# A change to a kernel

A Trainium2 kernel in Tile. Each change is traced through the code before it is run; then its result is given, and at the end why.

## The inputs

From the reference program:

~~~python
D_MODEL = 1024
BATCH = 1
SEQ = 256
DEPTH = 2
D_MIX = D_MODEL
D_CONV = D_MIX // 4
D_POOL = D_MIX // 4
D_ATTN = D_MIX // 2
N_HEADS = 4
HEAD_DIM = D_ATTN // (2 * N_HEADS)
V_DIM = 2 * HEAD_DIM
CONV_WIDTH = 31
POOL_WINDOWS = (2, 4, 8, 16)
N_POOL_GROUPS = len(POOL_WINDOWS)
POOL_GROUP_DIM = D_POOL // N_POOL_GROUPS
D_FF = 256 * ((8 * D_MODEL // 3 + 255) // 256)
D_IN = 2 * D_CONV + D_POOL + 3 * D_ATTN
Q_BLOCK = 128
NORM_EPS = 1e-6
CHUNK = 64
N_MIXERS = 2
N_A_LAYERS = (DEPTH + 1) // 2
N_B_LAYERS = DEPTH // 2
N_VRES = max(N_B_LAYERS - 1, 0)
PLE_DIM = 256
D_FF_2 = 2816
RMS_EPS = 1e-6
GMLP_BLOCK = 128
GMLP_WIDTH = 2 * D_MODEL
GMLP_GROUPS = 8
GMLP_GROUP_DIM = GMLP_WIDTH // GMLP_GROUPS
LN_EPS = 1e-5
RWKV_HEAD_DIM = 64
RWKV_HEADS = D_MODEL // RWKV_HEAD_DIM
DECAY_LORA = 64
AAA_LORA = 64
MV_LORA = 32
GATE_LORA = 160
GN_EPS = 64e-5
_drawn_inputs = setup_inputs
def setup_inputs(seed=0):
    out = dict(first_inputs(seed))
    for name, value in second_inputs(seed + 1).items():
        if name != "x":
            out[name + "_2"] = value
    return out
def setup_inputs(seed=0):
    import zlib
    import numpy as np
    out = dict(_drawn_inputs(seed))
    spreads = {}
    factors = {'conv_ln_gain': 4.245,
     'conv_ln_bias': 4.334,
     'q_norm': 3.16,
     'k_norm': 3.124,
     'attn_subln': 3.007,
     'ffn2_norm': 3.793,
     'a_b_in_2': 2.797,
     'b_k_k_2': 64.0,
     'b_a0_2': 2.678}
    for name, (base, spread) in spreads.items():
        noise = np.random.default_rng([zlib.crc32(name.encode()), seed]).standard_normal(out[name].shape)
        drawn = base * np.exp(spread * noise) if base else spread * noise
        out[name] = __import__('jax').numpy.asarray(drawn.astype(out[name].dtype))
    for name, factor in factors.items():
        out[name] = (out[name] * factor).astype(out[name].dtype)
    return out
~~~

## The kernel

This version passes the check below. Parts that the changes do not touch are left out, as marked.

~~~python
import math
from contextlib import ExitStack
import numpy as np
import concourse.bass as bass
import concourse.tile as tile
from concourse import mybir
from concourse.masks import make_identity
from concourse._compat import with_exitstack
F32 = mybir.dt.float32
F32R = mybir.dt.float32r
BF16 = mybir.dt.bfloat16
AF = mybir.ActivationFunctionType
# ... lines 13 to 82 left out
class Stream:
# ... lines 84 to 89 left out
    def _load(self, i):
# ... lines 91 to 99 left out
        for h in range(2):
# ... lines 101 to 104 left out
            nc.scalar.activation(hi, r, AF.Copy)
# ... lines 106 to 122 left out
class Net:
# ... lines 124 to 163 left out
    def rsq(self, out, ss, n, eps, post=None):
# ... lines 165 to 168 left out
        if post is None:
            g.tensor_tensor(out, ms, self.mhalf[:, :w], ALU.pow)
        else:
            r = self.sp.tile([P, 8], F32, tag="ms", name="msr", bufs=8)[:, :w]
            g.tensor_tensor(r, ms, self.mhalf[:, :w], ALU.pow)
            g.tensor_scalar(out, r, post, None, ALU.mult)
# ... lines 175 to 193 left out
    def xpose(self, t, gain):
# ... lines 195 to 198 left out
        ts = slice(t * P, t * P + P)
        with self.tc.high_priority():
            pts = []
            for hb in range(2):
                pt = self.ps([P, 4, P], f"xT{t}{hb}")
                for c in range(4):
                    k = hb * 4 + c
                    nc.tensor.transpose(pt[:, c, :], self.x[:, t, k * P:k * P + P], self.ident)
                pts.append(pt)
            for hb in range(2):
                for c in range(4):
                    k = hb * 4 + c
                    nc.scalar.activation(self.XH[:, k, ts], pts[hb][:, c, :], AF.Copy, scale=self.v(gain, k))
# ... lines 212 to 217 left out
    def split(self, hi, lo, src):
        self.nc.scalar.activation(hi, src, AF.Copy)
# ... lines 220 to 240 left out
class FFN(Phase):
    def __init__(self, net, gate, up, down, gain, post=None, rms=None):
        self.gate, self.up, self.down, self.gain, self.post, self.rms = gate, up, down, gain, post, rms
        super().__init__(net)
    def plan(self):
# ... lines 246 to 250 left out
        for j in range(5):
            self.bg[j] = [W.add(*colblock(self.gate, b * 512, j * 512)) for b in range(2)]
            self.bu[j] = [W.add(*colblock(self.up, b * 512, j * 512)) for b in range(2)]
# ... lines 254 to 256 left out
        self.bg[5] = [
            W.add((r(0), self.gate[b * 512:b * 512 + 512, 2560:2816].rearrange("(c p) n -> p c n", p=P)),
                  (r(256), self.up[b * 512:b * 512 + 512, 2560:2816].rearrange("(c p) n -> p c n", p=P)))
# ... lines 260 to 262 left out
    def proj(self, ps, blocks, t):
        n = self.net
        mm = n.nc.tensor.matmul
        ts = slice(t * P, t * P + P)
# ... lines 267 to 275 left out
    def run(self, mid):
        n = self.net
        nc, tc, W = n.nc, n.tc, n.W
        with tc.tile_pool(name="ffn", bufs=2) as fp:
# ... lines 280 to 283 left out
            if self.post is not None or self.rms is not None:
                gB = n.bcast(self.post if self.post is not None else self.rms, D, "gB", bufs=1)
# ... lines 286 to 297 left out
            def trans(j, t):
# ... lines 299 to 301 left out
                pt = n.ps([P, 4, P], f"hT{j}_{t}")
                with tc.high_priority():
                    for c in range(w):
                        nc.tensor.transpose(pt[:, c, :], hh[j, t][:, c * P:c * P + P], n.ident)
                    ts = slice(t * P, t * P + P)
                    n.split(gT[j][0][:, :w, ts], gT[j][1][:, :w, ts], pt[:, :w, :])
            def down(j, t, ks=range(4)):
                ts = slice(t * P, t * P + P)
# ... lines 310 to 318 left out
            for j in range(5):
                def gate(t):
                    ps = n.ps([P, 512], f"g{j}_{t}")
                    self.proj(ps, self.bg[j], t)
                    silu(j, t, ps)
                def up(t):
# ... lines 325 to 327 left out
                if j == 0:
                    gate(0)
                    up(0)
                    self.start(1)
                    gate(1)
                    up(1)
                else:
                    gate(0)
                    gate(1)
                    trans(j - 1, 0)
                    trans(j - 1, 1)
                    up(0)
                    up(1)
# ... lines 341 to 365 left out
    def finish(self, t, gB):
        n = self.net
        nc, tc = n.nc, n.tc
        with tc.high_priority():
# ... lines 370 to 375 left out
            if self.post is not None:
# ... lines 377 to 381 left out
class MixA(Phase):
# ... lines 383 to 398 left out
    def run(self, mid):
# ... lines 400 to 402 left out
        with tc.tile_pool(name="mixA", bufs=1) as mp:
# ... lines 404 to 409 left out
            up = mp.tile([P, 2, S + 16], F32, name="up")
# ... lines 411 to 422 left out
            nc.gpsimd.memset(up, 0.0)
# ... lines 424 to 445 left out
            def qkT(which, t, qn):
                with tc.high_priority():
                    pt = n.ps([P, 4, P], f"{which}T{t}")
                    for h in range(4):
                        nc.tensor.transpose(pt[:, h, :], qn[:, h // 2, 2 * (h % 2):2 * (h % 2) + 2, :].rearrange("p a b -> p (a b)"), n.ident)
                    ts = slice(t * P, t * P + P)
                    if which == "k":
                        nc.scalar.activation(kT[:, :, ts], pt, AF.Copy, scale=n.v(f"kg{l}"))
                    else:
                        nc.scalar.activation(qT[0][:, :, ts], pt, AF.Copy, scale=n.v(f"qg{l}", 0))
                        nc.vector.tensor_scalar(qT[1][:, :, ts], pt, n.v(f"qg{l}", 1), None, ALU.mult)
            qp = [n.ps([P, 512], f"q{t}") for t in range(2)]
            self.proj(qp[0], self.bq, 0)
            qn0 = qk("q", 0, qp[0])
            self.start(1)
            self.proj(qp[1], self.bq, 1)
            qn1 = qk("q", 1, qp[1])
# ... lines 463 to 481 left out
            nc.scalar.activation(rB.rearrange("p (a b) -> p a b", a=2), rp, AF.Copy)
# ... lines 483 to 501 left out
            def conv(m):
                for _ in range(m):
                    next(taps, None)
# ... lines 505 to 510 left out
            for t in range(2):
                vp = n.ps([P, 512], f"v{t}")
                self.proj(vp, self.bv, t)
                nc.scalar.activation(vt[:, t, :], vp, AF.Copy, scale=rs[:, t:t + 1])
# ... lines 515 to 524 left out
            def pool_win():
                U = up[:, :, 8:8 + S]
# ... lines 527 to 533 left out
                add(s2[:, :, 1:N], up[:, :, 0:N - 1], up[:, :, 1:N])
# ... lines 535 to 537 left out
                for g, src in enumerate((s2[:, 0], s4[:, 0], s8, s16)):
                    hp = slice((g % 2) * 64, (g % 2) * 64 + 64)
# ... lines 540 to 544 left out
            def s_a(t, h):
                sc = n.ps([P, 2, S], f"sc{t}{h}")
                for c in range(2):
                    nc.tensor.matmul(sc[:, c, :], identb, alibi[:, h, t, :], start=True, stop=False)
                    nc.tensor.matmul(sc[:, c, :], qT[c][:, h, t * P:t * P + P], kT[:, h, :], start=False, stop=True)
                with tc.high_priority():
                    mx = n.small(2, "mx")
                    nc.vector.tensor_reduce(out=mx, in_=sc, axis=AX.X, op=ALU.max, negate=True)
                    pr = work("pr")[:, :, :S]
                    z = n.small(2, "z")
                    for c in range(2):
                        nc.scalar.activation(pr[:, c, :], sc[:, c, :], AF.Exp, bias=mx[:, c:c + 1],
# ... lines 557 to 565 left out
            def s_b(t, h):
                a = st[t, h]
                pt = n.ps([P, 2, P], f"aT{t}{h}")
                for k in range(2):
                    nc.tensor.transpose(pt[:, k, :], a[:, k * P:k * P + P], n.ident)
                aT = mp.tile([P, 2, P], F32, tag="aT", name="aT", bufs=2)
                with tc.high_priority():
                    nc.scalar.activation(aT, pt, AF.Copy)
                st[t, h] = aT
            def s_c(t, h):
# ... lines 576 to 579 left out
                with tc.high_priority():
                    ss = n.sumsq(o, "oss")
                    r = n.small(1, "ors")
                    n.rsq(r, ss, P, EPS, post=1.0 - (0.8 - 0.6 * math.exp(-0.3 * l)))
                    on = mp.tile([P, P], F32, tag="on", name="on", bufs=2)
                    nc.scalar.activation(on, o, AF.Copy, scale=r)
                st[t, h] = on
            def s_d(t, h):
                pt = n.ps([P, P], f"oT{t}{h}")
                nc.tensor.transpose(pt, st[t, h], n.ident)
                ts = slice(t * P, t * P + P)
                with tc.high_priority():
                    g = n.v(f"subln{l}")
                    hi = YH[:, 4 + h, ts]
                    nc.scalar.activation(hi, pt, AF.Copy, scale=g)
                    nc.vector.scalar_tensor_tensor(YL[:, 4 + h, ts], pt, g, hi.bitcast(F32), ALU.mult, ALU.subtract)
            ac = {}
            def outp(t, ks):
                if t not in ac:
                    ac[t] = [n.acc([P, 512], f"y{t}{h}") for h in range(2)]
                ts = slice(t * P, t * P + P)
# ... lines 601 to 630 left out
            def poolw():
# ... lines 632 to 634 left out
                for c in range(2):
                    g = n.v(f"pool_s{l}", c)
                    hi = YH[:, 2 + c, :]
                    nc.scalar.activation(hi, po[:, c, :], AF.Copy, scale=g)
# ... lines 639 to 699 left out
class Gmlp(Phase):
# ... lines 701 to 714 left out
    def run(self, mid):
# ... lines 716 to 718 left out
        with tc.tile_pool(name="gmlp", bufs=2) as fp:
# ... lines 720 to 740 left out
            with tc.high_priority():
                for t in range(2):
# ... lines 743 to 746 left out
                    for c in range(4):
                        vs = vv[:, t, c * 512:c * 512 + 512]
                        nc.vector.scalar_tensor_tensor(vs, vs, mv[:, 0:1], gv[c], ALU.subtract, ALU.mult)
                        nc.scalar.activation(vs, vs, AF.Copy, scale=r)
# ... lines 751 to 760 left out
            def trans(j, t):
                if t == 0:
                    gT[j] = [fp.tile([P, 4, S], F32R, tag=f"gT{s}", name=f"gT{s}_{j}") for s in "hl"]
                pt = n.ps([P, 4, P], f"hT{j}_{t}")
                with tc.high_priority():
                    for c in range(4):
                        nc.tensor.transpose(pt[:, c, :], uu[j, t][:, c * P:c * P + P], n.ident)
                    ts = slice(t * P, t * P + P)
                    n.split(gT[j][0][:, :, ts], gT[j][1][:, :, ts], pt)
            def down(j, t):
                ts = slice(t * P, t * P + P)
# ... lines 772 to 779 left out
            for j in range(4):
                bB = n.bcast(A["a_b_in_2"][0, j * 512:j * 512 + 512], 512, "bB", pool=fp)
                up = [n.ps([P, 512], f"u{j}_{t}") for t in range(2)]
                for t in range(2):
                    self.proj(up[t], self.bu[j], t)
                    uu[j, t] = fp.tile([P, 512], F32, tag="uu", name=f"uu{j}_{t}", bufs=4)
                    gelu(uu[j, t], up[t], t, bB)
# ... lines 787 to 802 left out
class Ple(Phase):
# ... lines 804 to 824 left out
    def project(self, t, alloc):
        n = self.net
        ts = slice(t * P, t * P + P)
# ... lines 828 to 851 left out
class Rwkv(Phase):
# ... lines 853 to 867 left out
    def start(self, t):
# ... lines 869 to 877 left out
        ts = slice(t * P, t * P + P)
        with n.tc.high_priority():
# ... lines 880 to 886 left out
            for h in range(2):
                for c in range(4):
                    k = h * 4 + c
                    if h == t:
                        nc.scalar.activation(hT[:, k, ts], pts[h][:, c, :], AF.Copy, scale=n.v(self.gain, k))
                    else:
                        nc.vector.tensor_scalar(hT[:, k, ts], pts[h][:, c, :], n.v(self.gain, k), None, ALU.mult)
            for h in range(2):
                ks = slice(h * 4, h * 4 + 4)
# ... lines 896 to 900 left out
    def run(self, mid):
        with self.net.tc.tile_pool(name="rwkv", bufs=self.SLOTS) as mp:
            self._run(mid, mp)
    def _run(self, mid, mp):
# ... lines 905 to 939 left out
        act(E, e24, AF.Copy)
        identb = one([P], "identb", BF16)
        act(identb, n.ident, AF.Copy)
# ... lines 943 to 973 left out
        def k_sq(h, banks):
            for b in range(2):
                for m in range(2):
# ... lines 977 to 982 left out
                    if m == 1:
                        act(kr[h][:, b * 2:b * 2 + 2, :], banks[b], AF.Copy)
# ... lines 985 to 997 left out
        def k_kk(h, b16):
# ... lines 999 to 1002 left out
            with tc.high_priority():
                act(rnT.rearrange("p (a b) -> p a b", a=2), rtp, AF.Copy)
# ... lines 1005 to 1016 left out
        def lora_wa():
            lps = n.ps([P, S], "lora")
            for j, i in ((0, 3), (1, 4)):
                js = slice(j * 64, j * 64 + 64)
                for k in range(8):
# ... lines 1022 to 1024 left out
                    if k == 7:
                        with tc.high_priority():
                            act(waT[js], lps[js], AF.Copy if j else AF.Tanh)
# ... lines 1028 to 1067 left out
        def ab(h):
            for t in range(2):
                AR[t, h] = slot([4, 4, 64], f"AR{t}{h}")
                act(AR[t, h][:, :, 1:3, 0:1], pair(kkn[h], t)[:, :, :, 0:1], AF.Copy, scale=-1.0)
# ... lines 1072 to 1088 left out
        def r_out(h, banks):
            if h == 0:
                bon[0] = n.ps([P, 2, 16], "bon")
            for b in range(2):
                ks = slice(b * 2, b * 2 + 2)
# ... lines 1094 to 1111 left out
        for i, _ in enumerate(steps(self.bk[0], kb, Xk)):
            if i > 2:
                next(wa, None)
                next(wa, None)
# ... lines 1116 to 1118 left out
        for i, _ in enumerate(steps(self.bk[1], kb, Xk)):
            next(wa, None)
            next(wa, None)
            next(sq, None)
# ... lines 1123 to 1125 left out
            if i > 3:
                next(zz, None)
            if i > 5:
                next(kk, None)
# ... lines 1130 to 1135 left out
        for i, _ in enumerate(steps(self.br[0], rb, Xr)):
            next(kk, None)
            next(zz, None)
            next(sq, None)
# ... lines 1140 to 1142 left out
            next(gg, None)
            if i == 3:
                b16 = k_rn(1)
            if i == 6:
                kk = k_kk(1, b16)
                next(kk, None)
# ... lines 1149 to 1155 left out
        for i, _ in enumerate(steps(self.br[1], rb, Xr)):
            next(gg, None)
            mix(2, i, Xv[i // 4][:, i % 4, :])
            if i > 1:
                next(ro, None)
# ... lines 1161 to 1164 left out
        k_new(1)
        ro = r_out(1, rb)
        next(ro)
        next(ro)
        xa = n.xp.tile([P, 2, 32, 32], F32, tag="xh", name="xa")
        xb = n.xp.tile([P, 2, 32, 32], F32, tag="xl", name="xb")
        Cd, Ml, Tt, pr = xa[:, 0], xa[:, 1], xb[:, 0], xb[:, 1]
        nc.gpsimd.memset(Tt, 0.0)
        nc.gpsimd.memset(Tt.rearrange("p a b -> p (a b)")[:, ::33], 1.0)
        for t in range(2):
            bank = [(n.ps if t else n.acc)([P, 8, 64], f"n{t}{p}") for p in range(2)]
            next(ro, None)
            for k in range(8):
                for c in (2 * t, 2 * t + 1):
                    o = hi_(c) * 64
                    for p in range(2):
                        hs = slice(p * 64, p * 64 + 64)
                        mm(bank[p][o:o + 64, k, :], BK[t, k // 4][hs, k % 4, 1 + c % 2, :],
                           AR[t, k // 4][hs, k % 4, 1 + c % 2, :], start=True, stop=True)
            with tc.high_priority():
                for p in range(2):
                    l0 = t * 16 + p * 8
                    for b in range(4):
                        bs = slice(b * 32, b * 32 + 32)
                        dst = Cd[bs, :, l0:l0 + 8].rearrange("p t k -> p k t")
                        src = bank[p][bs, :, (b % 2) * 32:(b % 2) * 32 + 32]
                        if p == 0:
                            act(dst, src, AF.Copy)
                        else:
                            nc.vector.tensor_copy(dst, src)
        T1, T2 = slot([32, 32], "T1"), slot([32, 32], "T2")
        with tc.high_priority():
            nc.vector.transpose(Ml, Cd)
            for s in range(31):
                w = 31 - s
                o = pr.rearrange("p a b -> p (a b)")[:, :(s + 1) * w].rearrange("p (a b) -> p a b", b=w)
                tt_(o, Tt[:, 0:s + 1, s:s + 1].to_broadcast([P, s + 1, w]),
                    Ml[:, s + 1:, s:s + 1].rearrange("p a b -> p b a").to_broadcast([P, s + 1, w]), ALU.mult)
                tt_(Tt[:, 0:s + 1, s + 1:], Tt[:, 0:s + 1, s + 1:], o, ALU.add)
            nc.vector.transpose(T2, Tt)
            nc.vector.transpose(T1, Tt.rearrange("p s t -> p t s"))
        V = {}
        UV = {}
        def v_proj(half):
            for t in range(2):
                ts = slice(t * P, t * P + P)
                ps = n.ps([P, 512], f"v{t}{half}")
                for k in range(8):
                    mm(ps, Xv[k // 4][:, k % 4, ts], W.cols(self.bv[half][k // 4], k % 4)[0], start=(k == 0), stop=(k == 7))
                    if k % 2:
                        yield
                if half == 0:
                    V[t] = slot([16, 64], f"V{t}")
                with tc.high_priority():
                    act(V[t][:, half * 8:half * 8 + 8, :].rearrange("p a b -> p (a b)"), ps, AF.Copy)
        def v_stack(t):
            for c in (2 * t, 2 * t + 1):
                UV[c] = (ring if c < 2 else slot)([16, 64], f"UV{c}")
                rs = slice(lo_(c) * 64, lo_(c) * 64 + 64)
                act(UV[c][rs], V[t][rs], AF.Copy)
        def bonus(t):
            tt_(V[t], V[t], bons[:, t].unsqueeze(2).to_broadcast([P, 16, 64]), ALU.mult)
        G = {}
        def make_G(c):
            G[c] = [(ring if c < 2 else slot)([8, P], f"G{c}{p}") for p in range(2)]
            for q in range(2):
                bank = [n.ps([P, 4, P], f"g{c}{q}{p}") for p in range(2)]
                for i in range(4):
                    for p in range(2):
                        k = q * 4 + i
                        hs = slice(p * 64, p * 64 + 64)
                        mm(bank[p][:, i, :], stack(BK, c, k)[hs], stack(AR, c, k)[hs], start=True, stop=True)
                with tc.high_priority():
                  for p in range(2):
                    tt_(G[c][p][:, q * 4:q * 4 + 4, :], bank[p],
                        gmask[:, c % 2, :].unsqueeze(1).to_broadcast([P, 4, P]), ALU.mult)
        BKt = {}
        def make_BKt(c):
            BKt[c] = ring([8, P], f"BKt{c}", "wlo") if c < 2 else slot([8, P], f"BKt{c}")
            for q in range(2):
# ... lines 1245 to 1251 stand in the diff
            o = hi_(c) * 64
# ... lines 1253 to 1267 stand in the diff
                for k in range(8):
                    for p in range(2):
                        mm(zp[b1, 2 * k + p, :], Q[b2, 2 * k + p, :], T1[b2, :, lane(k, p)], start=True, stop=True)
                act(Z[t][b1, :, 32:64], zp[b1], AF.Copy)
            yield
        def scan(c):
            t, par = c // 2, c % 2
            a0, r0 = hi_(c) * 64, lo_(c) * 64
            ah, rh = slice(a0, a0 + 64), slice(r0, r0 + 64)
            xy = [n.acc([P, 8, 64], f"xy{c}{q}") for q in range(2)]
            if par == 0:
                Y[t] = slot([16, 64], f"Y{t}")
            for q in range(2):
                for i in range(4):
                    if c:
                        k = q * 4 + i
                        mm(xy[q][:, 2 * i:2 * i + 2, :].rearrange("p a b -> p (a b)"), stack(AR, c, k), ST[:, k, :],
                           start=(i == 0), stop=False, skip_group_check=True)
                for h in range(8):
                    k, p = q * 4 + h // 2, h % 2
                    mm(xy[q][ah, h, :], G[c][p][rh, k, ah], UV[c][rh, q * 8 + h, :], start=(c == 0 and h == 0), stop=True,
                       skip_group_check=True)
                with tc.high_priority():
                    act(X[ah, q * 8:q * 8 + 8, :], xy[q][ah], AF.Copy)
            yield
            for q in range(2):
                up = n.ps([P, 8, 64], f"u{c}{q}")
# ... lines 1295 to 1304 stand in the diff
                    sp = n.ps([P, 4, P], f"st{c}{q}")
                    for i in range(4):
                        k = q * 4 + i
                        mm(sp[:, i, :], BKt[c][:, k, :], UV[c][:, 2 * k:2 * k + 2, :].rearrange("p a b -> p (a b)"),
                           start=True, stop=True)
                    with tc.high_priority():
                        for p in range(2):
                            hs = slice(p * 64, p * 64 + 64)
                            sv = ST[hs, q * 4:q * 4 + 4, p * 64:p * 64 + 64]
                            if c:
                                tt_(sv, sp[hs, :, p * 64:p * 64 + 64], sv, ALU.add)
                            tt_(sv, sv if c else sp[hs, :, p * 64:p * 64 + 64],
                                Pc[hs, c, q * 4:q * 4 + 4].unsqueeze(2).to_broadcast([64, 4, 64]), ALU.mult)
                for h in range(8):
                    k, p = q * 4 + h // 2, h % 2
                    mm(xy[q][rh, h, :], G[c][p][:, k, rh], UV[c][:, q * 8 + h, :], start=(c == 0 and h == 0), stop=True,
                       skip_group_check=True)
                act(Y[t][rh, q * 8:q * 8 + 8, :], xy[q][rh], AF.Copy)
            yield
        gT = one([2, 2, P], "gT")
        late = {}
        def gate_load():
            late["ly"] = [n.bcast(A["b_lnx_2"][0, j], D, "s", pool=mp, bufs=self.SLOTS) for j in range(2)]
            g2 = late["g2"] = [slot([D], f"g2_{i}") for i in range(2)]
            dma(out=g2[0], in_=A["b_g2_2"][0, 0:128])
            dma(out=g2[1][0:32], in_=A["b_g2_2"][0, 128:160])
        def gate_T(t):
            gp = n.ps([P, 2, P], f"gT{t}")
            nc.tensor.transpose(gp[:, 0, :], gs[:, t, 0:128], n.ident)
            nc.tensor.transpose(gp[0:32, 1, :], gs[:, t, 128:160], n.ident)
            act(gT[:, t, 0, :], gp[:, 0, :], AF.Copy)
            act(gT[0:32, t, 1, :], gp[0:32, 1, :], AF.Copy)
        gl, c1 = {}, {}
        def gate(t):
            ly, g2 = late["ly"], late["g2"]
            gl[t] = slot([D], f"gl{t}")
            c1[t] = V[t].rearrange("p a b -> p (a b)")
            tt_(c1[t], c1[t], ly[1], ALU.add)
            for half in range(2):
                hs = slice(half * 512, half * 512 + 512)
                ps = n.ps([P, 512], f"g{t}{half}")
                mm(ps, gT[:, t, 0, :], g2[0][:, hs], start=True, stop=False)
                mm(ps, gT[0:32, t, 1, :], g2[1][0:32, hs], start=False, stop=True)
                tt_(gl[t][:, hs], ps, ly[0][:, hs], ALU.mult)
                tt_(c1[t][:, hs], ps, c1[t][:, hs], ALU.mult)
        def post(t):
            with tc.high_priority():
                for q in range(2):
                    hs = slice(q * 512, q * 512 + 512)
                    y = Y[t][:, q * 8:q * 8 + 8, :]
                    yf = Y[t].rearrange("p a b -> p (a b)")[:, hs]
                    sm = n.sp.tile([P, 8], F32, tag="gn", name="gsum", bufs=6)
                    nc.vector.tensor_reduce(out=sm, in_=y, axis=AX.X, op=ALU.add)
                    nc.vector.tensor_scalar(sm, sm, 1.0 / 64, None, ALU.mult)
                    tt_(y, y, sm.unsqueeze(2).to_broadcast([P, 8, 64]), ALU.subtract)
                    sq = n.sp.tile([P, 8, 64], F32, tag="rtmp", name=f"ysq{t}{q}", bufs=2)
                    act(sq, y, AF.Square)
                    vr = n.sp.tile([P, 8], F32, tag="gn", name="gvar", bufs=6)
                    nc.vector.tensor_reduce(out=vr, in_=sq, axis=AX.X, op=ALU.add)
                    r = n.sp.tile([P, 8], F32, tag="gn", name="gr", bufs=6)
                    n.rsq(r, vr, 64, 64e-5)
                    tt_(yf, yf, gl[t][:, hs], ALU.mult)
                    tt_(y, y, r.unsqueeze(2).to_broadcast([P, 8, 64]), ALU.mult)
                    tt_(yf, yf, c1[t][:, hs], ALU.add)
        yh, yl = {}, {}
        def post_T(t):
            yf = Y[t].rearrange("p a b -> p (a b)")
            yh[t], yl[t] = (slot([8, P], f"y{s}{t}", F32R) for s in "hl")
            with tc.high_priority():
                for q in range(2):
                    pt = n.ps([P, 4, P], f"yT{t}{q}")
                    for i in range(4):
                        nc.tensor.transpose(pt[:, i, :], yf[:, (q * 4 + i) * P:(q * 4 + i) * P + P], n.ident)
                    qs = slice(q * 4, q * 4 + 4)
                    n.split(yh[t][:, qs, :], yl[t][:, qs, :], pt)
        ac = {}
        def outp(t, ks=range(8)):
            if t not in ac:
                ac[t] = [n.acc([P, 512], f"y{t}{h}") for h in range(2)]
            for k in ks:
                for half in range(2):
                    wh, wl = W.rows(self.bo[k // 2], k % 2, half)
                    n.mm3(ac[t][half], yh[t][:, k, :], yl[t][:, k, :], wh, wl, k == 0, k == 7)
        W.place = {self.bo[3]: (mp, "s", "s", self.SLOTS)}
        vp = v_proj(0)
        for _ in vp:
            next(ro, None)
        bons = one([2, 16], "bons")
        act(bons, bon[0], AF.Copy)
        vp = v_proj(1)
        for _ in vp:
            pass
# ... lines 1397 to 1404 stand in the diff
            Z[t] = xz[:, t * D:t * D + D].rearrange("p (h s) -> p h s", s=64)
        X = xs[:, 0:D].rearrange("p (h i) -> p h i", i=64)
        ST = xs[:, D:2 * D].rearrange("p (k i) -> p k i", i=P)
        for o in (32, 96):
            nc.gpsimd.memset(xz.rearrange("p (h s) -> p h s", s=64)[o:o + 32, :, 0:32], 0.0)
        nc.gpsimd.memset(ST, 0.0)
        Y = [None, None]
        zz = [make_Z(c) for c in range(4)]
        sc = [scan(c) for c in range(4)]
        next(zz[0])
        make_G(1)
        next(zz[0])
        make_BKt(1)
        next(zz[1])
        W.stop = None
        next(sc[0])
        next(zz[1])
        next(sc[0])
        next(sc[0])
        make_G(2)
        v_stack(1)
        next(sc[1])
# ... lines 1427 to 1452 stand in the diff
        outp(1, range(6))
        mid()
        outp(1, range(6, 8))
        rms_resid(n, 1, ac[1], gB)
STEPS = [(k, l) for l in range(L) for k in ("ffn1", "mixA", "ffn2")] + [
    (k, i) for i in range(L) for k in ("f1", "mix", "f2", "ple")]
@with_exitstack
def tile_net(ctx: ExitStack, tc: tile.TileContext, A, out, steps=STEPS):
    nc = tc.nc
    n = Net(ctx, tc, A, out)
    def phase(kind, i):
        if kind in ("ffn1", "ffn2"):
            return FFN(n, A[f"{kind}_w_gate"][i], A[f"{kind}_w_up"][i], A[f"{kind}_w_down"][i], f"{kind}_norm{i}",
                       post=A["post_norm"][i] if kind == "ffn2" else None)
        if kind == "mixA":
            return MixA(n, i)
        if kind in ("f1", "f2"):
            j = int(kind[1]) - 1
            w = A["ffn_w13_2"][i, j]
            return FFN(n, w[:, :FF], w[:, FF:], A["ffn_w2_2"][i, j], f"ng{i}_{4 * j}", rms=A["norm_g_2"][i, 4 * j + 1])
        if kind == "mix":
            return Gmlp(n, "ng0_2", A["norm_g_2"][0, 3]) if i == 0 else Rwkv(n, "ng1_2", A["norm_g_2"][1, 3])
        return Ple(n, i)
    phases = [phase(*s) for s in steps]
    with tc.manual_schedule(engines={mybir.EngineType.PE}):
        n.constants()
        phases[0].start(0)
        for i, p in enumerate(phases):
            nxt = (lambda q=phases[i + 1]: q.start(0)) if i + 1 < len(phases) else (lambda: None)
            p.run(nxt)
    ov = out.rearrange("b (t p) d -> p (b t) d", p=P)
    for t in range(2):
        nc.sync.dma_start(out=ov[:, t, :], in_=n.x[:, t, :])
_INS = ["x", "ffn1_w_gate", "ffn1_w_up", "ffn1_w_down", "w_in", "pool_w", "lambda_q1", "lambda_k1", "lambda_q2",
        "lambda_k2", "w_out", "ffn2_w_gate", "ffn2_w_up", "ffn2_w_down", "post_norm", "norm_g_2", "ffn_w13_2",
        "ffn_w2_2", "ple_w_gate_2", "ple_w_proj_2", "a_w_in_2", "a_b_in_2", "a_v_gain_2", "a_w_out_2", "b_w_in_2",
        "b_w1_2", "b_w2_2", "b_a1_2", "b_a2_2", "b_g1_2", "b_g2_2", "b_lnx_2", "b_w_out_2"]
_OUTS = [((1, S, D), "float32")]
def _arrays(inputs):
    a = {n: np.ascontiguousarray(inputs[n]) for n in _INS}
    a["vec"] = np.ascontiguousarray(np.concatenate([v for _, v in _vec_parts(inputs)], axis=1))
    a["ws_t"] = np.ascontiguousarray(np.asarray(inputs["a_w_s_2"])[0].transpose(2, 0, 1))
    a["p_t"] = np.ascontiguousarray(np.asarray(inputs["p_2"])[:, 0].transpose(0, 2, 1))
    a.update(_constants())
    return a
def kernel(**inputs):
    import concourse.bacc as _bacc
    import concourse.tile as _tile
    from concourse import mybir as _mybir
    from concourse.bass_utils import run_bass_kernel_spmd as _run
    nc = _bacc.Bacc("TRN2", target_bir_lowering=False, num_devices=1)
    arrays, args = {}, {}
    for name, a in _arrays(inputs).items():
        arrays[f"in_{name}_dram"] = a
        args[name] = nc.dram_tensor(f"in_{name}_dram", a.shape, _mybir.dt.from_np(a.dtype), kind="ExternalInput").ap()
    shape, dtype = _OUTS[0]
    out = nc.dram_tensor("out_0_dram", shape, _mybir.dt.from_np(np.dtype(dtype)), kind="ExternalOutput").ap()
    with _tile.TileContext(nc) as tc:
        tile_net(tc, args, out)
    r = _run(nc, [arrays], core_ids=[0])
    return r.results[0]["out_0_dram"]
~~~

## The check

Each version is built for the chip and then run in the instruction-level simulator with its race detector on. The run must end, and the outputs must be finite and agree with the reference within bounds. A version can fail by a data race, a semaphore race, a deadlock, NaN or inf, wrong values, a read of memory that it has not written, or a refusal by the build. The simulator fills memory that was never written with NaN and refuses most reads of bytes that still belong to an earlier tile. Tile gives a tile its slot at its first write; tiles of one tag take their slots in the order in which the code first writes them, while other ready work may be reordered; a deadlock over slots is found when the kernel is built.

## Change 1, to the kernel above

~~~diff
--- before.py
+++ after.py
@@ -1245,7 +1245,8 @@
                 pt = n.ps([P, 4, P], f"bkt{c}{q}")
                 for i in range(4):
                     nc.tensor.transpose(pt[:, i, :], stack(BK, c, q * 4 + i), n.ident)
-                act(BKt[c][:, q * 4:q * 4 + 4, :], pt, AF.Copy)
+                copy = nc.vector.tensor_copy if c < 2 else nc.scalar.copy
+                copy(BKt[c][:, q * 4:q * 4 + 4, :], pt)
         Z = {}
         def make_Z(c):
             t = c // 2
@@ -1253,15 +1254,15 @@
             b1, b2 = slice(o, o + 32), slice(o + 32, o + 64)
             lane = lambda k, p: t * 16 + p * 8 + k
             with tc.high_priority():
-                for b, cs in ((b1, slice(0, 32)), (b2, slice(32, 64))):
-                    act(Z[t][b].rearrange("s (k p) t -> s p k t", p=2)[:, :, :, cs],
-                        T1[b, :, t * 16:t * 16 + 16].rearrange("s t (p k) -> s p k t", p=2), AF.Copy)
+                for b, cs, copy in ((b1, slice(0, 32), nc.scalar.copy), (b2, slice(32, 64), nc.vector.tensor_copy)):
+                    copy(Z[t][b].rearrange("s (k p) t -> s p k t", p=2)[:, :, :, cs],
+                         T1[b, :, t * 16:t * 16 + 16].rearrange("s t (p k) -> s p k t", p=2))
                 qp = n.ps([P, 16, 32], f"zq{c}")
                 for k in range(8):
                     for p in range(2):
                         mm(qp[b2, 2 * k + p, :], G[c][p][b1, k, o + 32:o + 64], T2[b1, :, lane(k, p)], start=True, stop=True)
                 Q = n.sp.tile([P, 16, 32], F32, tag="rtmp", name=f"Q{c}", bufs=2)
-                act(Q[b2], qp[b2], AF.Copy)
+                (nc.vector.tensor_copy if c < 2 else nc.scalar.copy)(Q[b2], qp[b2])
             yield
             with tc.high_priority():
                 zp = n.ps([P, 16, 32], f"zo{c}")
@@ -1295,10 +1296,7 @@
                 for h in range(8):
                     mm(up[ah, h, :], Z[t][ah, q * 8 + h, :], X[ah, q * 8 + h, :], start=True, stop=True)
                 with tc.high_priority():
-                    if q == 0:
-                        act(UV[c][ah, 0:8, :], up[ah], AF.Copy)
-                    else:
-                        nc.vector.tensor_copy(UV[c][ah, 8:16, :], up[ah])
+                    act(UV[c][ah, q * 8:q * 8 + 8, :], up[ah], AF.Copy)
             yield
             for q in range(2):
                 if c < 3:
@@ -1397,8 +1395,6 @@
         make_G(0)
         make_BKt(0)
         v_stack(0)
-        gate_T(0)
-        gate_T(1)
         xz = n.xp.tile([P, 8, S], F32, tag="xh", name="xz").rearrange("p a b -> p (a b)")
         xs = n.xp.tile([P, 8, S], F32, tag="xl", name="xs").rearrange("p a b -> p (a b)")
         for t in range(2):
@@ -1427,26 +1423,27 @@
         next(zz[2])
         next(sc[1])
         next(zz[2])
-        next(sc[1])
         make_G(3)
         W.load(self.bo[1])
         make_BKt(2)
+        gate_T(0)
+        gate_T(1)
         gate_load()
-        bonus(0)
-        bonus(1)
-        gate(0)
-        post(0)
         next(sc[2])
         next(zz[3])
         next(sc[2])
         next(zz[3])
+        bonus(0)
+        gate(0)
         next(sc[2])
+        post(0)
+        bonus(1)
         gate(1)
-        post_T(0)
         next(sc[3])
         next(sc[3])
         next(sc[3])
         post(1)
+        post_T(0)
         outp(0)
         rms_resid(n, 0, ac[0], gB)
         post_T(1)
~~~

### Trace

1. The diff in order.
 - Hunk 1, `make_BKt`: the PSUM to SBUF copy of `pt` into `BKt[c]` goes to VectorE for c < 2, to `nc.scalar.copy` otherwise.
 - Hunk 2, `make_Z`: the two copies from `T1` into `Z[t]` split over ScalarE (b1) and VectorE (b2). The `Q[b2]` copy (tag "rtmp", bufs 2) goes to VectorE for c < 2.
 - Hunk 3, `scan` stage 2: both halves of `UV[c][ah]` go through ScalarE.
 - Hunk 4: `gate_T(0)` and `gate_T(1)` leave their place after `v_stack(0)`.
 - Hunk 5: one `next(sc[1])` goes. `gate_T` comes after `make_BKt(2)`. `bonus`, `gate`, `post` and `post_T(0)` move later among the steps of `sc[2]` and `sc[3]`.

2. Hunk 1. `copy(BKt[c][:, q * 4:q * 4 + 4, :], pt)` writes [P, 4, 128] from a [P, 4, P] PSUM tile. VectorE may read PSUM, and it writes SBUF here. q = 0 fills k 0 to 3, q = 1 fills k 4 to 7, so the bytes are the same as before. The wait is generated from the new instruction's own accesses. Closed.

3. Hunk 2. For c = 0, `b1 = slice(o, o + 32)` and `b2 = slice(o + 32, o + 64)`. The old loop made the same two copies with the same `cs`: columns 0:32 for b1, 32:64 for b2. Input and output start on the same partition in each copy. Could the split lose the order with the later `act(Z[t][b1, :, 32:64], zp[b1], AF.Copy)`? That one writes columns 32:64 of b1, which neither copy touches, and the memset of `[o:o + 32, :, 0:32]` for o in (32, 96) covers the b2 columns 0:32. The four quarters are disjoint and each has a writer. `Q[b2]` is read only as `Q[b2, ...]`, so the unwritten rest of Q is not read. Closed.

4. Hunk 3. q = 0 writes `UV[c][ah, 0:8, :]` and q = 1 writes `UV[c][ah, 8:16, :]`, by `q * 8:q * 8 + 8`. Same bytes and same shape [64, 8, 64]. ScalarE reads PSUM legally. Closed.

5. Hunk 4 and the moved `gate_T`. It writes `gT`, allocated by `one([2, 2, P], "gT")`, and its reader is `gate(t)`. In the new order `gate_T(0)`, `gate_T(1)` and `gate_load()` all stand before `gate(0)`. `gs` is read later than before; its allocation and any sharing of its storage lie in left-out lines, so that lifetime cannot be totalled here. The name-to-writer order is kept: `gT[0:32, t, 1, :]` is written and only `gT[0:32, t, 1, :]` is read.

6. Hunk 5, the generator steps. `scan(c)` has three yields. Trip 1 runs the `xy` matmuls and the X copy. Trip 2 runs `up` and the UV copy. Trip 3 runs the `if c < 3` state update, the matmuls into `xy[q][rh, h, :]`, and `act(Y[t][rh, q * 8:q * 8 + 8, :], xy[q][rh], AF.Copy)`. A full chunk therefore needs three `next` calls.
 - `sc[0]`: three calls, the last two adjacent before `make_G(2)`.
 - `sc[1]`, before: one after `v_stack(1)`, one between the two `next(zz[2])`, one before `make_G(3)`. After: the first two only.
 - `sc[2]`: three. `sc[3]`: three adjacent.
 Is the missing call made elsewhere in the new order? The added lines are gate_T, bonus, gate, post and post_T calls; the lines after `outp(0)` are `rms_resid`, `post_T(1)`, `outp(1, ...)`, `mid()`. None advances `sc[1]`. Building a generator runs nothing, so trip 3 of chunk 1 never emits an instruction.

7. What trip 3 of chunk 1 wrote. With c = 1, t = 0 and par = 1, it wrote `Y[0][rh]` for 64 partitions from `lo_(1) * 64`, and updated ST. `Y[0]` is made in `sc[0]` by `if par == 0: Y[t] = slot([16, 64], ...)`. Chunk 0 writes only its own `rh`, 64 partitions from `lo_(0) * 64`. Could one chunk's rows cover both halves? A slice of 64 partitions cannot cover 128. `post`, `post_T` and `rms_resid` are the following consumers; no other printed line before `post(0)` writes `Y[0]`. So 64 of its 128 partitions have no writer.

8. The reader. `post(0)` takes `y = Y[t][:, q * 8:q * 8 + 8, :]` with t = 0, q = 0, and its first instruction is `nc.vector.tensor_reduce(out=sm, in_=y, axis=AX.X, op=ALU.add)`. That reads all 128 partitions. No wait can order it against a write that does not exist. The slot comes from the rwkv pool, whose 's' tiles rotate (AR, V, G and `late` share `slot`), and the SBUF below was used by the earlier phases' pools. The bytes under the missing rows thus very probably belong to an earlier tile, and such a read is refused. Were they virgin, they would hold the NaN fill. Either way the access is a read of memory that this tile never wrote.

9. The state. ST after chunk 1 lacks its update and the decay by `Pc[hs, 1, ...]`. `scan(2)` reads `ST[:, k, :]`, written by the memset and chunk 0, so that read is defined but its numbers are wrong. This would be a value fault, seen only at the end of a run that step 8 stops sooner.

10. Could the build fail before that? Dropping trip 3 removes readers of `xy[q]`, `BKt[1]`, `G[1]` and `UV[1]`, which lets their slots go sooner, so it adds no wait. The slot requests change from ly, g2, gl0, Y[1], gl1 to ly, g2, Y[1], gl0, gl1. yh0 and yl0 still follow gl1. For gl0 the new predecessor Y[1] is first written in trip 3 of `sc[2]`, or its slot is taken there, and that trip stands before `post(0)` in PE order; nothing in it needs gl0. SLOTS and the stream's placement are left out, so the full cycle check cannot be formed. "rtmp" has 2 buffers; Q3 is now written before ysq00, and Q3's reader `zp` is emitted before `post(0)` asks for its buffer. No cycle is visible there.

11. PSUM accumulation. The `xy` group for c = 1 writes `xy[q][ah]`, read by trip 1. The stack matmuls with `start=(i == 0), stop=False` also wrote the rh rows, which now stay unread. Here, with `skip_group_check=True` on these matmuls, the unread partial sum harms nothing; the next tile in that bank starts with its own `start=True`.

12. Weighing. The engine moves of hunks 1 to 3 close. The dropped third `next(sc[1])` is certain on every schedule: half of `Y[0]` has no writer and `post(0)` reads it. The wrong recurrence state ranks below it, as finite values would be compared only at the end. A slot cycle is only possible and not shown. The forecast is a refused read of bytes never written through `Y[0]`.

Verdict before the run: it reads memory that it has not written, or goes out of bounds (chance of passing: 2 in 100).

### Result

The version read memory that it had not written, or went out of bounds.

~~~text
RuntimeError: Attempt to read data for sbuf tensor Y0_14894 (id: 2434) accessed memory that's potentially conflicting with
  - sg1_13691 (line 910, id: 2293)
~~~

## Trying a fix

Steps 6 to 8 found this: the dropped third `next(sc[1])` leaves half of `Y[0]` unwritten. The message's Y0_14894 (id 2434) is that tile; sg1_13691 (line 910, id 2293) is the earlier tile whose bytes remain. The third trip must return before `sc[2]` reads ST.

~~~diff
--- before.py
+++ after.py
@@ -1424,4 +1424,5 @@
         next(sc[1])
         next(zz[2])
+        next(sc[1])
         make_G(3)
         W.load(self.bo[1])
~~~

Each scan gets three steps again, so `Y[0]` is whole before `post(0)` and ST is updated before `sc[2]`. The step lengthens the lives of `xy`, `G[1]`, `BKt[1]` and `UV[1]`, but only to where the passing kernel ended them. First writes still run gl0, Y1, gl1, yh0, yl0. The later `post(0)` and `gate_T` could hide a slot or lifetime fault, since SLOTS and `gs` are left out; that risk looks small. Chance of passing: 91 in 100.

The patched version passed the check.

The run confirms that the restored third trip was what the check lacked; the patched version was not run on a chip. The patch cures the fault and gives up only the removal of one `next(sc[1])`. By the data flow the call could also stand later, before the first `next(sc[2])`, which is untested. The run covers the other hunks together, so none is proven alone.

## Why change 1 failed

The deciding rule comes from the stated check and the message: most reads of bytes that still belong to an earlier tile are refused, and the read of `Y[0]` was one of them. Before the change, the third `next(sc[1])` before `make_G(3)` emitted `act(Y[t][rh, q * 8:q * 8 + 8, :], xy[q][rh], AF.Copy)` for chunk 1, so `nc.vector.tensor_reduce(out=sm, in_=y, axis=AX.X, op=ALU.add)` in `post(0)` met written rows only.

By the code a chip would be harmed too (not run): half of `Y[0]` would be stale data normalised into the output, and the later chunks would start from a wrong state.

The trace in hindsight. The forecast was right. The message settles step 8's open choice: the bytes belonged to an earlier tile, not to fresh memory.

Step 7 is false in "`post`, `post_T` and `rms_resid` are the following consumers": `rms_resid` takes `ac[0]`, and only `post` and `post_T` read `Y[0]`.

Step 10 is false in "For gl0 the new predecessor Y[1]". Slots go by first write. `gate(0)` writes `gl[0]` before the third `next(sc[2])` writes `Y[1]`, so the order stays gl0, Y[1], gl1.

Steps 5 and 10 left the lifetime of `gs` and the slot cycle to left-out lines. The patched version passes with the moved `gate_T`, `gate` and `post` calls as changed.

To carry over. When a change moves, adds or drops `next` calls on generators that emit instructions, count the calls per generator against the stretches that its yields end, since a stretch never reached leaves its writes missing while later readers may still cover the whole tile.
